# A change to a kernel

A Trainium2 kernel in raw Bass. Each change is traced through the code before it is run; then its result is given, and at the end why.

## The inputs

From the reference program:

~~~python
D_MODEL = 1024
BATCH = 1
SEQ = 2048
DEPTH = 1
HEAD_DIM = 64
W_A = D_MODEL // 4
W_B = D_MODEL // 2
W_C = D_MODEL // 4
NH_A = W_A // HEAD_DIM
NH_B = W_B // HEAD_DIM
NG_C = 4
G_C = W_C // NG_C
N_HEADS_TOTAL = NH_A + NH_B + W_C // HEAD_DIM
MIX_WIDTH = W_A + W_B + W_C
IN_COLS = 2 * W_A + 3 * W_B + W_C
CHUNK = 128
SB_BLOCK = 128
POOL_WINDOWS = (2, 4, 8, 16)
D_FF = ((8 * D_MODEL // 3) + 127) // 128 * 128
CONV_WIDTH = 3
EPS = 1e-6
kernel_name = "hybrid_sgu_stickbreak_pool_convffn"
_drawn_inputs = setup_inputs
def setup_inputs(seed: int = 0) -> dict:
    key = jax.random.key(seed)
    ks = jax.random.split(key, 16)
    f32 = jnp.float32
    def nrm(k, shape, scale):
        return jax.random.normal(k, shape, f32) * scale
    return {
        "x": nrm(ks[0], (BATCH, SEQ, D_MODEL), 1.0),
        "norm1_g": 1.0 + nrm(ks[1], (DEPTH, D_MODEL), 0.05),
        "w_in": nrm(ks[2], (DEPTH, D_MODEL, IN_COLS), D_MODEL ** -0.5),
        "sgu_norm_g": 1.0 + nrm(ks[3], (DEPTH, W_A), 0.05),
        "sgu_w": nrm(ks[4], (DEPTH, NH_A, CHUNK, CHUNK), 0.05),
        "sgu_b": 1.0 + nrm(ks[5], (DEPTH, NH_A, CHUNK), 0.05),
        "pool_w": nrm(ks[6], (DEPTH, NG_C, G_C, G_C), G_C ** -0.5),
        "pool_scale": 1.0 + nrm(ks[7], (DEPTH, W_C), 0.05),
        "mix_norm_g": 1.0 + nrm(ks[8], (DEPTH, MIX_WIDTH), 0.05),
        "w_o": nrm(ks[9], (DEPTH, MIX_WIDTH, D_MODEL), MIX_WIDTH ** -0.5),
        "norm2_g": 1.0 + nrm(ks[10], (DEPTH, D_MODEL), 0.05),
        "w_up": nrm(ks[11], (DEPTH, D_MODEL, 2 * D_FF), D_MODEL ** -0.5),
        "conv_w": nrm(ks[12], (DEPTH, CONV_WIDTH, 2 * D_FF), CONV_WIDTH ** -0.5),
        "conv_b": nrm(ks[13], (DEPTH, 2 * D_FF), 0.01),
        "w_down": nrm(ks[14], (DEPTH, D_FF, D_MODEL), D_FF ** -0.5),
        "final_g": 1.0 + nrm(ks[15], (D_MODEL,), 0.05),
    }
def setup_inputs(seed=0):
    import zlib
    import numpy as np
    out = dict(_drawn_inputs(seed))
    spreads = {}
    factors = {'sgu_norm_g': 8.0, 'sgu_b': 7.794, 'pool_scale': 3.039, 'conv_b': 8.0}
    for name, (base, spread) in spreads.items():
        noise = np.random.default_rng([zlib.crc32(name.encode()), seed]).standard_normal(out[name].shape)
        drawn = base * np.exp(spread * noise) if base else spread * noise
        out[name] = __import__('jax').numpy.asarray(drawn.astype(out[name].dtype))
    for name, factor in factors.items():
        out[name] = (out[name] * factor).astype(out[name].dtype)
    return out
~~~

## The kernel

This version passes the check below. Parts that the changes do not touch are left out, as marked.

~~~python
from contextlib import ExitStack
import concourse.bass as bass
# ... lines 3 to 8 stand in the diff
P = 128
S, D = 2048, 1024
KD = D // P
HD, NHB = 64, 8
NHT = 16
NB = S // P
TW = 512
NT = S // TW
BPT = TW // P
DFF = 2816
NF = DFF // P
EPS = 1e-6
FIRST_PIECES = 2
BIG = 1e30
QSCALE = HD ** -0.5
CHUNK_ORDER = [4, 8, 5, 9, 0, 6, 10, 1, 7, 11, 2, 3, 12, 13]
def attention_slots():
    return [(T, c, i, (i + 1) * P if c == T else TW) for T in range(NT) for c in range(T, -1, -1) for i in range(BPT)]
def split_products(pe, out, parts, first=True, last=True):
    n = len(parts)
    for i, (sh, sl, mh, ml) in enumerate(parts):
        pe.matmul(out, sh, mh, start=first and i == 0, stop=False)
        pe.matmul(out, sh, ml, start=False, stop=False)
        mm = pe.matmul(out, sl, mh, start=False, stop=last and i == n - 1)
    return mm
def project_norm(nc, io, mem):
    hT_hi, hT_lo, ident = mem["hT_hi"], mem["hT_lo"], mem["ident"]
    q_chunk, k_chunk = 0, 1
    with ExitStack() as ctx:
        def sb(name, shape, dt=F32):
            return ctx.enter_context(nc.sbuf_tensor("pn_" + name, shape, dt))
# ... lines 40 to 49 left out
        wv_hi = sb("wv_hi", [P, KD, 512], F32R)
        wv_lo = sb("wv_lo", [P, KD, 512], F32R)
        wc_raw = sb("wc_raw", [P, KD, P])
        wc_hi = sb("wc_hi", [P, KD, P], F32R)
        wc_lo = sb("wc_lo", [P, KD, P], F32R)
        chunk_hi, chunk_lo = ([own[:], old[:, 0:2].rearrange("p a (b c) -> p (a b) c", c=P)]
                              for own, old in ((wc_hi, wv_hi), (wc_lo, wv_lo)))
        staged = sb("staged", [P, 2, 2 * TW])
        v_out = [staged[:, n].rearrange("s (h a e) -> s h a e", h=NHB, a=2) for n in range(2)]
        qk_out = [staged[:, n].rearrange("c (a t) -> c a t", a=2) for n in range(2)]
        turned = [ctx.enter_context(nc.psum_tensor(f"pn_turned{i}", [P, TW], F32)) for i in range(4)]
# ... lines 61 to 69 left out
        turned_done, turned_high, turned_split = sem("turned_done"), sem("turned_high"), sem("turned_split")
# ... lines 71 to 75 left out
        def _(sp):
# ... lines 77 to 82 left out
            for k in range(KD):
# ... lines 84 to 90 left out
            sp.dma_start(wc_raw[:], io["w_chunks"][q_chunk]).then_inc(wc_loaded, 16)
            for b in range(NB):
# ... lines 93 to 95 left out
                sp.dma_start(io["v_hbm"][:, b // BPT, :, b % BPT, :].rearrange("h s e -> s h e"),
                             staged[:, b % 2].rearrange("s (h a) -> s h a", h=NHB)).then_inc(stored[b % 2], 16)
                if b == 1:
                    sp.wait_ge(wc_split, 1)
                    sp.dma_start(wc_raw[:], io["w_chunks"][k_chunk]).then_inc(wc_loaded, 16)
            for n in range(NQK):
                dst = io["q_hbm"] if n < NT else io["k_hbm"]
                cols = slice(n % NT * TW, (n % NT + 1) * TW)
                sp.wait_ge(prod_split, NB + n + 1)
                sp.dma_start(dst[:, 0:P, cols].rearrange("a c t -> c a t"),
                             staged[:, n % 2].rearrange("c (a t) -> c a t", a=2)).then_inc(stored[n % 2], 16)
            for slot in range(2):
                sp.wait_ge(stored[slot], 16 * (NB + NQK) // 2)
        @block.gpsimd
        def _(pool):
            pool.memset(ident[:], 0.0).then_inc(ident_zero, 1)
            pool.wait_ge(ident_zero, 1)
            pool.affine_select(out=ident[:], in_=ident[:], compare_op=ALU.not_equal, fill=1.0, base=0,
# ... lines 114 to 119 left out
            for k in range(KD):
# ... lines 121 to 125 left out
                pool.tensor_tensor(wv_lo[:, k], wv_raw[:, k % 2], wv_hi[:, k].bitcast(F32), ALU.subtract).then_inc(wv_split, 1)
            def split_chunk(n):
# ... lines 128 to 130 left out
                pool.tensor_tensor(chunk_lo[n], wc_raw[:], chunk_hi[n].bitcast(F32), ALU.subtract).then_inc(wc_split, 1)
# ... lines 132 to 138 left out
        def _(act):
            for b in range(NB + 2):
                if b < NB:
                    act.wait_ge(x_loaded[b % 2], 16 * (b // 2 + 1))
                    if b >= 2:
                        act.wait_ge(turned_done, 2 * (b - 1))
                    act.activation(xn[:, b % 2], x_in[:, b % 2], ACT.Square, accum_out=sumsq[:, b:b + 1]).then_inc(sumsq_done, 1)
                if 1 <= b <= NB:
                    for n in (2 * (b - 1), 2 * (b - 1) + 1):
                        act.wait_ge(turned_done, n + 1)
                        dst = hT_hi[:, 4 * (n % 2):4 * (n % 2) + 4, (b - 1) * P:b * P]
                        act.activation(dst, turned[n % 4][:].rearrange("p (k t) -> p k t", k=4), ACT.Copy).then_inc(turned_high, 1)
                if b >= 2:
# ... lines 152 to 155 left out
                    act.activation(v_out[n % 2][:, :, 0, :].bitcast(F32R), prod[n % 2][:].rearrange("p (h e) -> p h e", h=NHB),
                                   ACT.Copy).then_inc(prod_high, 1)
            for n in range(NQK):
                act.wait_ge(prod_done, NB + n + 1)
                act.wait_ge(stored[n % 2], 16 * ((NB + n) // 2))
                act.activation(qk_out[n % 2][:, 0].bitcast(F32R), prod[n % 2][:], ACT.Copy,
                               scale=QSCALE if n < NT else 1.0).then_inc(prod_high, 1)
        @block.vector
        def _(dve):
            dve.wait_ge(gain_loaded, 16)
            for b in range(NB + 2):
                if b < NB:
                    dve.wait_ge(sumsq_done, b + 1)
                    dve.tensor_scalar(meansq[:, b:b + 1], sumsq[:, b:b + 1], 1.0 / D, EPS, ALU.mult, ALU.add).then_inc(meansq_done, 1)
                    dve.wait_ge(rstd_done, b + 1)
                    dve.scalar_tensor_tensor(out=xn[:, b % 2], in0=x_in[:, b % 2], scalar=rstd[:, b:b + 1], in1=gain[:],
                                             op0=ALU.mult, op1=ALU.mult).then_inc(xn_done, 1)
                if 1 <= b <= NB:
                    for n in (2 * (b - 1), 2 * (b - 1) + 1):
                        dve.wait_ge(turned_high, n + 1)
                        ks = slice(4 * (n % 2), 4 * (n % 2) + 4)
                        dve.tensor_tensor(hT_lo[:, ks, (b - 1) * P:b * P], turned[n % 4][:].rearrange("p (k t) -> p k t", k=4),
                                          hT_hi[:, ks, (b - 1) * P:b * P].bitcast(F32), ALU.subtract).then_inc(turned_split, 1)
                if b >= 2:
                    n = b - 2
                    dve.wait_ge(prod_high, n + 1)
                    dve.tensor_tensor(v_out[n % 2][:, :, 1, :].bitcast(F32R), prod[n % 2][:].rearrange("p (h e) -> p h e", h=NHB),
                                      v_out[n % 2][:, :, 0, :], ALU.subtract).then_inc(prod_split, 1)
            for n in range(NQK):
                dve.wait_ge(prod_high, NB + n + 1)
                dve.scalar_tensor_tensor(out=qk_out[n % 2][:, 1].bitcast(F32R), in0=prod[n % 2][:], scalar=QSCALE if n < NT else 1.0,
                                         in1=qk_out[n % 2][:, 0], op0=ALU.mult, op1=ALU.subtract).then_inc(prod_split, 1)
        @block.tensor
        def _(pe):
            pe.wait_ge(ident_ready, 1)
            def turn(b):
                pe.wait_ge(xn_done, b + 1)
                for n in (2 * b, 2 * b + 1):
                    if n >= 4:
                        pe.wait_ge(turned_split, n - 3)
                    for j in range(4):
                        k = 4 * (n % 2) + j
                        mm = pe.transpose(turned[n % 4][:, j * P:(j + 1) * P], xn[:, b % 2, k * P:(k + 1) * P], ident[:])
                    mm.then_inc(turned_done, 1)
            turn(0)
            turn(1)
            for b in range(NB):
                if b == 0:
                    pe.wait_ge(wv_split, KD)
                pe.wait_ge(turned_split, 2 * b + 2)
                if b >= 2:
                    pe.wait_ge(prod_split, b - 1)
                ts = slice(b * P, (b + 1) * P)
                split_products(pe, prod[b % 2][:], [(hT_hi[:, k, ts], hT_lo[:, k, ts], wv_hi[:, k], wv_lo[:, k])
                                                    for k in range(KD)]).then_inc(prod_done, 1)
                if b + 2 < NB:
                    turn(b + 2)
            for n in range(NQK):
                T = n % NT
                pe.wait_ge(wc_split, n // NT + 1)
                pe.wait_ge(prod_split, NB + n - 1)
                ts = slice(T * TW, (T + 1) * TW)
                split_products(pe, prod[n % 2][:], [(chunk_hi[n // NT][:, k], chunk_lo[n // NT][:, k], hT_hi[:, k, ts],
                                                     hT_lo[:, k, ts]) for k in range(KD)]).then_inc(prod_done, 1)
def attend(nc, io, mem):
    hT_hi, hT_lo, ident = mem["hT_hi"], mem["hT_lo"], mem["ident"]
# ... lines 222 to 235 stand in the diff
    def ends_tile(s):
        _, c, i, _ = HEAD[s % PER_HEAD]
        return c == 0 and i == BPT - 1
    def tile_number(s):
        return sum(ends_tile(r) for r in range(s))
    with ExitStack() as ctx:
        def sb(name, shape, dt=F32):
            return ctx.enter_context(nc.sbuf_tensor("at_" + name, shape, dt))
        def sem(name):
            return ctx.enter_context(nc.semaphore("at_" + name))
# ... lines 246 to 253 stand in the diff
        k_t = sb("k_t", [P, 2, TW], F32R)
# ... lines 255 to 268 stand in the diff
        scan_done, weight_done, carry_done = sem("scan_done"), sem("weight_done"), sem("carry_done")
        turned_done, turned_high, turned_split = sem("turned_done"), sem("turned_high"), sem("turned_split")
# ... lines 271 to 276 stand in the diff
                body(p)
            body(3)
        def has(p, s):
            return s < PER_PAIR and not (isinstance(p, int) and p == 0 and s < 0)
        def last(p):
            return isinstance(p, int) and p == 3
        block = ctx.enter_context(nc.Block())
        @block.sync
        def _(sp):
            def load_q(p, e, T):
                slot = T % 2
                for a in (1, 0):
                    for half in range(2):
                        sp.dma_start(q_t[half * HD:(half + 1) * HD, slot, a].bitcast(F32),
                                     io["q_hbm"][a, bass.ds(p * P + e * HD, HD), T * TW:(T + 1) * TW]).then_inc(q_loaded[slot], 16)
            def load_k(p, g):
                T, c, _, _ = HEAD[BPT * g % PER_HEAD]
                e = g // GROUPS
                for half in (1, 0):
                    sp.dma_start(k_t[half * HD:(half + 1) * HD, g % 2].bitcast(F32),
                                 io["k_hbm"][half, bass.ds(p * P + e * HD, HD), c * TW:(c + 1) * TW]).then_inc(k_loaded[g % 2], 16)
            def load_v(p, g):
                T, c, _, _ = HEAD[BPT * g % PER_HEAD]
                sp.dma_start(v_t[:, g % 2].bitcast(F32).rearrange("s j e -> s (j e)"),
                             io["v_hbm"][bass.ds(2 * p + g // GROUPS, 1), c].rearrange("h s j e -> s (h j e)")).then_inc(v_loaded[g % 2], 16)
            def store_y(p, s):
                e, T = s % PER_PAIR // PER_HEAD, HEAD[s % PER_HEAD][0]
                head = 2 * p + e if s >= 0 else 2 * p - 1
                sp.wait_ge(y_copied, p * 8 + tile_number(s) + 1 if s >= 0 else p * 8)
                sp.dma_start(io["o_hbm"][bass.ds(head, 1), :, T * TW:(T + 1) * TW].rearrange("h e t -> (h e) t"), y_out[:]).then_inc(y_stored, 16)
            def store_fill(p, f):
                sp.wait_ge(fill_split, p * NFILL + f + 1)
                cols = slice(f % NT * TW, (f % NT + 1) * TW)
                if last(p) or f // NT == 2:
                    row = p + (f // NT if last(p) else 0)
                    sp.dma_start(io["ap_hbm"][bass.ds(row, 1), :, cols].rearrange("n c t -> (n c) t"), staged[:, 0]).then_inc(fill_stored, 16)
                else:
                    dst = io["q_hbm"] if f // NT == 0 else io["k_hbm"]
                    sp.dma_start(dst[:, bass.ds(p * P + P, P), cols].rearrange("a c t -> c a t"), staged[:]).then_inc(fill_stored, 16)
            def pair(p):
                for g in range(2 * GROUPS):
                    s = BPT * g
                    T = HEAD[s % PER_HEAD][0]
                    if is_diag(s) and not (last(p) and s // PER_HEAD == 1 and T == NT - 1):
                        e, T1 = (s // PER_HEAD, T + 1) if T < NT - 1 else (s // PER_HEAD + 1, 0)
                        if has(p, s - 1):
                            sp.wait_ge(scores_done, p * PER_PAIR + s)
                        if e == 2:
                            sp.wait_ge(fill_stored, p * (NFILL * 16) + 8 * 16)
                        load_q(p, e, T1)
                    if not (last(p) and g == 2 * GROUPS - 1):
# ... lines 328 to 347 stand in the diff
            sp.dma_start(w_raw[:], io["w_chunks"][2]).then_inc(w_loaded, 16)
            pairs(sp, pair)
            store_y(3, PER_PAIR - 1)
            sp.wait_ge(y_stored, 16 * NHB * NT)
            sp.wait_ge(fill_stored, 16 * 4 * NFILL)
        @block.gpsimd
        def _(pool):
            pool.memset(y_out[:, 0:P], 0.0).then_inc(mask_zero, 1)
            pool.wait_ge(mask_zero, 1)
            pool.affine_select(out=y_out[:, 0:P], in_=y_out[:, 0:P], compare_op=ALU.is_gt, fill=-BIG, base=0,
                               pattern=[[-1, P]], channel_multiplier=1).then_inc(mask_set, 1)
            def pair(p):
                for s in range(PER_PAIR):
                    _, _, i, w = HEAD[s % PER_HEAD]
# ... lines 362 to 370 stand in the diff
            def pair(p):
                for s in range(PER_PAIR + (TURN_LAG if last(p) else 0)):
                    if s < PER_PAIR:
                        _, _, i, w = HEAD[s % PER_HEAD]
# ... lines 375 to 391 stand in the diff
                        n0 = r % BPT * P if is_diag(r) else 0
                        at = p * PER_PAIR + r
                        act.wait_ge(turned_done, at + 1)
                        if has(p, r - 2):
                            act.wait_ge(av_done, at - 1)
                        act.activation(att_hi[:, r % 2, n0:TW], turned[r % 2][:, n0:TW], ACT.Copy).then_inc(turned_high, 1)
# ... lines 398 to 426 stand in the diff
                        if not (isinstance(p, int) and p == 0 and tiles == 0):
                            dve.wait_ge(y_stored, (p * 8 + tiles) * 16)
                        dve.tensor_copy(y_out[:], y_acc[:]).then_inc(y_copied, 1)
                    for f in range(NFILL):
# ... lines 431 to 442 stand in the diff
                        dve.wait_ge(turned_high, p * PER_PAIR + r + 1)
# ... lines 444 to 463 stand in the diff
            def scores(p, s):
                T, _, i, w = HEAD[s % PER_HEAD]
                g = s // BPT
                if i == 0:
                    pe.wait_ge(k_loaded[g % 2], 32 * (p * GROUPS + g // 2 + 1))
# ... lines 469 to 481 stand in the diff
                if j == 0:
                    pe.wait_ge(weight_done, p * PER_PAIR + r + BPT)
                if has(p, r - 2):
# ... lines 485 to 491 stand in the diff
                n0 = j * P if is_diag(r) else 0
                pe.wait_ge(turned_split, p * PER_PAIR + r + 1)
                if j == 0:
                    pe.wait_ge(v_loaded[g % 2], 16 * (p * GROUPS + g // 2 + 1))
                starts = is_diag(r) and j == 0
                if starts:
                    tiles = tile_number(r)
                    if not (isinstance(p, int) and p == 0 and tiles == 0):
                        pe.wait_ge(y_copied, p * 8 + tiles)
                v = v_t[:, g % 2, j]
                pe.matmul(y_acc[:, n0:TW], v, att_hi[:, r % 2, n0:TW], start=starts, stop=False)
                pe.matmul(y_acc[:, n0:TW], v, att_lo[:, r % 2, n0:TW], start=False,
                          stop=ends_tile(r % PER_PAIR)).then_inc(av_done, 1)
            def project(p, s):
                for f in range(NFILL):
                    part = s - FILL_START[f]
                    if not 0 <= part < FILL_STEPS:
                        continue
                    w, T = f // NT, f % NT
# ... lines 511 to 524 stand in the diff
                for s in range(PER_PAIR + (AV_LAG if last(p) else 0)):
                    if s < PER_PAIR:
                        scores(p, s)
                    if has(p, s - TURN_LAG):
                        turn(p, s - TURN_LAG)
                    if has(p, s - AV_LAG):
                        multiply_v(p, s - AV_LAG)
                    if s < PER_PAIR:
                        project(p, s)
            pe.wait_ge(mask_ready, 1)
            pairs(pe, pair)
HALO = 16
POOL_WINDOWS = (2, 4, 8, 16)
def mix(nc, io, mem):
    ident = mem["ident"]
    with ExitStack() as ctx:
        def sb(name, shape, dt=F32):
            return ctx.enter_context(nc.sbuf_tensor("mx_" + name, shape, dt))
        def sem(name):
            return ctx.enter_context(nc.semaphore("mx_" + name))
        def sem2(name):
            return [sem(name + "0"), sem(name + "1")]
        wo_raw = mem["wo_raw"]
        wo_hi, wo_lo = sb("wo_hi", [P, KD, D], F32R), sb("wo_lo", [P, KD, D], F32R)
# ... lines 549 to 553 left out
        yT_hi, yT_lo = sb("yT_hi", [P, 2, KD, P], F32R), sb("yT_lo", [P, 2, KD, P], F32R)
        xn = sb("xn", [P, D])
        h_out = sb("h_out", [P, 2, 2, KD, P])
# ... lines 557 to 569 left out
        gelu_turned, y_b, small = (ctx.enter_context(nc.psum_tensor("mx_" + n, [P, TW], F32)) for n in ("gelu_turned", "y_b", "small"))
        turned = ctx.enter_context(nc.psum_tensor("mx_turned", [P, 2, TW], F32))
# ... lines 572 to 585 left out
        def pipeline(engine, slot, start, end):
            for b in range(start, 4):
                slot(b // 2, b % 2)
            with engine.Fori(2, 6) as i:
                slot(i, 0)
                slot(i, 1)
            for b in range(12, end + 1):
                slot(b // 2, b % 2)
# ... lines 594 to 600 left out
        WO_SHARE = {(-2, 1): range(0, 3), (-1, 0): range(3, 6), (-1, 1): range(6, KD)}
        block = ctx.enter_context(nc.Block())
        @block.sync
        def _(sp):
            def tokens(k):
                return bass.ds(k * P, P)
# ... lines 607 to 609 left out
            def load_p(k, q):
                if early(k):
                    src, dst = io["ap_hbm"][4:6, :, 0:P], p_t[:, q, :, HALO:HALO + P]
                else:
                    src, dst = io["ap_hbm"][4:6, :, bass.ds(k * P - HALO, HALO + P)], p_t[:, q]
# ... lines 615 to 617 left out
            def load_for_ffn_up():
                for half in range(2):
                    sp.dma_start(mem["w_raw"][:, half], io["w_up"][0, half].rearrange("c k m -> c (k m)")).then_inc(mem["w_loaded"][half], 16)
                for q in range(2):
                    sp.wait_ge(h_stored[q], 32 * BPT // 2)
                for piece in range(FIRST_PIECES):
                    ks = slice(piece * KD // FIRST_PIECES, (piece + 1) * KD // FIRST_PIECES)
                    for a in range(2):
                        sp.dma_start(mem["first_tile"][:, a, ks].bitcast(F32), io["h2_hbm"][a, ks, :, 0:TW].rearrange("k c t -> c k t")).then_inc(mem["first_loaded"][piece], 16)
            def slot(i, parity):
# ... lines 628 to 663 left out
            for g in range(4):
                rows = slice(g % 2 * HD, g % 2 * HD + HD)
# ... lines 666 to 670 left out
            pipeline(sp, slot, -3, NB + 1)
# ... lines 672 to 675 left out
        def _(pool):
# ... lines 677 to 682 left out
            def add_windows(k, h, q):
                tok, p = p_t[:, q], HALO + P
                lo, hi = slice(0, HD), slice(HD, P)
# ... lines 686 to 706 left out
            def slot(i, parity):
# ... lines 708 to 717 left out
                if at:
                    inverse_root(y_stat, ymean_done, ystd_done, at[0])
                    pool.wait_ge(yn_done, at[0] + 1)
                    pool.tensor_tensor(y_t[:, at[2]], y_t[:, at[2]], mix_g[:], ALU.mult).then_inc(yg_done, 1)
            pool.wait_ge(halo_zero, 2)
            pipeline(pool, slot, -3, NB + 1)
        @block.scalar
        def _(act):
            def slot(i, parity):
# ... lines 727 to 731 left out
                if at:
                    k, h, q = at
                    for n in range(2):
# ... lines 735 to 737 left out
                        act.activation(h_out[:, q, 0, 4 * n:4 * n + 4].bitcast(F32R),
                                       turned[:, n].rearrange("p (k t) -> p k t", k=4), ACT.Copy).then_inc(hT_high, 1)
                at = stage(i, parity, 2)
                if at:
# ... lines 742 to 745 left out
                    act.activation(y_t[:, q, 256:768], y_b[:], ACT.Copy).then_inc(yb_copied, 1)
# ... lines 747 to 759 left out
                if at:
                    k, h, q = at
                    for n in range(2):
# ... lines 763 to 765 left out
                        act.activation(yT_hi[:, q, 4 * n:4 * n + 4], turned[:, n].rearrange("p (k t) -> p k t", k=4),
                                       ACT.Copy).then_inc(yT_high, 1)
# ... lines 768 to 771 left out
                if isinstance(i, int) and (i, parity) in WO_SHARE:
                    for k in WO_SHARE[i, parity]:
                        act.wait_ge(wo_loaded[k // 4], 16)
                        act.activation(wo_hi[:, k], wo_raw[:, k], ACT.Copy).then_inc(wo_high, 1)
            pipeline(act, slot, -3, NB + 1)
        @block.vector
        def _(dve):
            dve.tensor_copy(two_ident[0:HD], ident[0:HD, 0:HD]).then_inc(const_ready, 1)
            dve.tensor_copy(two_ident[HD:P], ident[HD:P, HD:P]).then_inc(const_ready, 1)
            dve.wait_ge(const_loaded, 16 * N_CONST)
            def mean_plus_eps(stat, n, done):
                dve.tensor_scalar(stat[:, 1], stat[:, 0], 1.0 / n, EPS, ALU.mult, ALU.add).then_inc(done, 1)
# ... lines 784 to 787 left out
            def add_residual(k, h, q, n):
                cols = slice(n * TW, (n + 1) * TW)
# ... lines 790 to 792 left out
                dve.tensor_tensor(x_t[:, q, cols], proj[:, n], x_t[:, q, cols], ALU.add).then_inc(x2_done, 1)
            def slot(i, parity):
# ... lines 795 to 798 left out
                if at:
                    k, h, q = at
                    for n in range(2):
                        dve.wait_ge(hT_high, k * 2 + n + 1)
                        dve.tensor_tensor(h_out[:, q, 1, 4 * n:4 * n + 4].bitcast(F32R), turned[:, n].rearrange("p (k t) -> p k t", k=4),
                                          h_out[:, q, 0, 4 * n:4 * n + 4], ALU.subtract).then_inc(hT_split, 1)
                if heads:
# ... lines 806 to 811 left out
                    dve.tensor_tensor(mean[:], window[:], (inv_first if early(k) else inv_rest)[:], ALU.mult).then_inc(mean_done, 1)
# ... lines 813 to 815 left out
                    dve.tensor_tensor(pooled[:], mean[:], p_t[:, q, :, HALO:HALO + P], ALU.subtract).then_inc(pooled_done, 1)
                    dve.wait_ge(vstd_done, k + 1)
                    dve.tensor_tensor(per_head(v_n[:], 4), per_head(gelu_turned[:, 256:512], 4), spread(v_stat[:, 2], 4), ALU.mult).then_inc(vn_done, 1)
# ... lines 819 to 821 left out
                if heads:
                    dve.wait_ge(vn_done, k + 1)
                    dve.tensor_tensor(v_g[:], v_n[:], sgu_g[:], ALU.mult).then_inc(vg_done, 1)
                if second_norm:
                    k, h, q = second_norm
                    dve.wait_ge(xstd_done, k + 1)
                    dve.scalar_tensor_tensor(out=xn[:], in0=x_t[:, q], scalar=x_stat[:, 2], in1=norm2_g[:],
                                             op0=ALU.mult, op1=ALU.mult).then_inc(xn_done, 1)
# ... lines 830 to 833 left out
                if at:
                    k, h, q = at
                    for n in range(2):
                        dve.wait_ge(yT_high, k * 2 + n + 1)
                        dve.tensor_tensor(yT_lo[:, q, 4 * n:4 * n + 4], turned[:, n].rearrange("p (k t) -> p k t", k=4),
                                          yT_hi[:, q, 4 * n:4 * n + 4].bitcast(F32), ALU.subtract).then_inc(yT_split, 1)
                if heads:
# ... lines 841 to 843 left out
                    dve.tensor_tensor(y_t[:, q, 768:1024], small[:, 256:512], pool_scale[:], ALU.mult)
                    dve.wait_ge(sb_done, k + 1)
                    dve.wait_ge(yb_copied, k + 1)
                    dve.tensor_tensor(y_t[:, q, 0:256], s_b[:], gelu_turned[:, 0:256], ALU.mult).then_inc(y_done, 1)
# ... lines 848 to 852 left out
                    dve.tensor_tensor(per_head(y_t[:, q], NHT), per_head(y_t[:, q], NHT), spread(y_stat[:, 2], NHT), ALU.mult).then_inc(yn_done, 1)
# ... lines 854 to 859 left out
        def _(pe):
            def project(k, q, n):
# ... lines 862 to 867 left out
                cols = slice(n * TW, (n + 1) * TW)
                split_products(pe, proj[:, n], [(yT_hi[:, q, c], yT_lo[:, q, c], wo_hi[:, c, cols], wo_lo[:, c, cols])
                                                for c in range(KD)]).then_inc(proj_done, 1)
            def turn(src, done):
                for n in range(2):
                    for j in range(4):
                        c = 4 * n + j
                        mm = pe.transpose(turned[:, n, j * P:(j + 1) * P], src[:, c * P:(c + 1) * P], ident[:])
                    mm.then_inc(done, 1)
            def slot(i, parity):
# ... lines 878 to 888 left out
                if at:
# ... lines 890 to 896 left out
                    for j in range(2):
                        mm = pe.matmul(small[:, 256 + j * P:256 + (j + 1) * P], pooled[:, j], pool_w[:, j], start=True, stop=True)
# ... lines 899 to 903 left out
                if at:
# ... lines 905 to 908 left out
                    for j in range(4):
                        mm = pe.transpose(gelu_turned[:, j * P:(j + 1) * P], a_t[:, q, j], ident[:])
# ... lines 911 to 914 left out
                    for j in range(NHB):
                        mm = pe.matmul(y_b[:, j * HD:(j + 1) * HD], o_t[:, q, j], two_ident[:], start=True, stop=True)
# ... lines 917 to 928 left out
def ffn_up(nc, io, mem):
    with ExitStack() as ctx:
        def sb(name, shape, dt=F32):
            return ctx.enter_context(nc.sbuf_tensor("up_" + name, shape, dt))
# ... lines 933 to 936 left out
        w_raw = mem["w_raw"][:].rearrange("c n (k m) -> c n k m", k=KD)
        w_hi, w_lo = sb("w_hi", [P, 2, KD, P], F32R), sb("w_lo", [P, 2, KD, P], F32R)
# ... lines 939 to 944 left out
        w_loaded, first_loaded, gated_stored = mem["w_loaded"], mem["first_loaded"], mem["gated_stored"]
        w_high, w_split = sem("w_high"), sem("w_split")
# ... lines 947 to 949 left out
        LAST = NF - 1
        def tile_cols(T, back=0):
# ... lines 952 to 954 left out
        def _(sp):
# ... lines 956 to 978 left out
        def _(pool):
            def split(c, half):
                pool.wait_ge(w_high, c * 2 + half + 1)
                pool.tensor_tensor(w_lo[:, half], w_raw[:, half], w_hi[:, half].bitcast(F32), ALU.subtract).then_inc(w_split, 1)
            def gate(c):
# ... lines 984 to 1003 left out
        def _(act):
# ... lines 1005 to 1009 left out
            def last_tap(c, half):
# ... lines 1011 to 1013 left out
                act.activation(z_c[:, half], z[half][:], ACT.Identity, bias=per_channel(c, half, 3),
                               scale=per_channel(c, half, 2)).then_inc(tap2_done, 1)
# ... lines 1016 to 1031 left out
            for half in range(2):
                for T in range(NT):
                    act.wait_ge(z_done[half], LAST * NT + T + 1)
                    act.activation(z_c[:, half, tile_cols(T)], z[half][:, tile_cols(T)], ACT.Identity, bias=per_channel(LAST, half, 3),
                                   scale=per_channel(LAST, half, 2)).then_inc(tap2_done, 1)
# ... lines 1037 to 1040 left out
        def _(dve):
            def taps(c, half, n, cols):
                for tap, done, ready in ((1, tap1_done, tap2_done), (0, conv_done, tap1_done)):
                    back = 2 - tap
# ... lines 1045 to 1057 left out
        def _(pe):
            def product(half, T):
                cols = slice(T * TW, (T + 1) * TW)
# ... lines 1061 to 1082 left out
def ffn_down(nc, io, mem):
    with ExitStack() as ctx:
        def sb(name, shape, dt=F32):
            return ctx.enter_context(nc.sbuf_tensor("dn_" + name, shape, dt))
# ... lines 1087 to 1090 left out
        w_first, w_rest = mem["w_raw"], sb("w_rest", [P, NF - 2, D])
        w_hi, w_lo = sb("w_hi", [P, 2, D], F32R), sb("w_lo", [P, 2, D], F32R)
# ... lines 1093 to 1099 left out
        acc = [ctx.enter_context(nc.psum_tensor(f"dn_acc{j}", [P, D], F32)) for j in range(BPT)]
        w_loaded, g_loaded, gated_stored = mem["down_loaded"], mem["g_loaded"], mem["gated_stored"]
# ... lines 1102 to 1106 left out
        HEAD = 4
# ... lines 1108 to 1124 left out
        def _(sp):
# ... lines 1126 to 1150 left out
        def _(pool):
# ... lines 1152 to 1169 left out
        def _(act):
# ... lines 1171 to 1195 left out
        def _(dve):
# ... lines 1197 to 1227 left out
        def _(pe):
            def step(T, n, q, start, stop):
                pe.wait_ge(split_done, n * 2 + 2)
                for j in range(BPT):
# ... lines 1232 to 1234 left out
                    for half in range(2):
                        cols = slice(half * TW, (half + 1) * TW)
                        mm = split_products(pe, acc[j][:, cols], [(g_hi[:, q, t], g_lo[:, q, t], w_hi[:, q, cols], w_lo[:, q, cols])],
# ... lines 1238 to 1253 left out
def build(nc, io, upto=5):
    def hbm(name, shape):
        io[name] = nc.dram_tensor(name, shape, F32, kind="Internal").ap()
# ... lines 1257 to 1264 left out
    with ExitStack() as ctx:
        mem = {"ident": ctx.enter_context(nc.sbuf_tensor("ident", [P, P], F32))}
        with ExitStack() as front:
            for n in ("hT_hi", "hT_lo"):
                mem[n] = front.enter_context(nc.sbuf_tensor(n, [P, KD, S], F32R))
# ... lines 1270 to 1274 left out
        with nc.sbuf_tensor("wo_raw", [P, KD, D], F32) as mem["wo_raw"]:
            pass
        for n, shape, dt in (("first_tile", [P, 2, KD, TW], F32R), ("w_raw", [P, 2, D], F32), ("g_raw", [P, 2, TW], F32), ("gated", [P, S], F32)):
            mem[n] = ctx.enter_context(nc.sbuf_tensor(n, shape, dt))
        mem["w_loaded"] = [sem("w_up_loaded0"), sem("w_up_loaded1")]
# ... lines 1280 to 1324 left out
    io = {n: nc.dram_tensor(f"in_{n}", v.shape, F32, kind="ExternalInput").ap() for n, v in arrays.items()}
# ... lines 1326 to 1329 left out
~~~

## The check

Each version is built for the chip and then run in the instruction-level simulator with its race detector on. The run must end, and the outputs must be finite and agree with the reference within bounds. A version can fail by a data race, a semaphore race, a deadlock, NaN or inf, wrong values, a read of memory that it has not written, or a refusal by the build. The simulator fills memory that was never written with NaN and refuses most reads of bytes that still belong to an earlier tile.

## Change 1, to the kernel above

~~~diff
--- before.py
+++ after.py
@@ -3,6 +3,7 @@
 from concourse import mybir
 F32 = mybir.dt.float32
 F32R = mybir.dt.float32r
+BF16 = mybir.dt.bfloat16
 ACT = mybir.ActivationFunctionType
 ALU = mybir.AluOpType
 AX_X = mybir.AxisListType.X
@@ -222,14 +223,23 @@
     HEAD = attention_slots()
     PER_HEAD, PER_PAIR = len(HEAD), 2 * len(HEAD)
     GROUPS = PER_HEAD // BPT
-    TURN_LAG, AV_LAG, OUT_LAG = 5, 7, 8
+    TURN_LAG, AV_LAG = 7, 9
     NFILL = 12
-    FILL_START = [2 + f * (PER_PAIR - 2) // NFILL for f in range(NFILL)]
     FILL_STEPS = 6
     MM_PER_STEP = 3 * KD // FILL_STEPS
-    SPLIT_HIGH, SPLIT_LOW, SPLIT_AFTER = [10, 37, 79], [12, 39, 79], [-4, 4, 12]
-    CHUNK_SLOT = [0, 1, 0]
-    LOAD_RAW = [1, 4, 11]
+    CHUNK_START = [1, 28, 55]
+    FILL_START = [CHUNK_START[f // NT] + f % NT * FILL_STEPS for f in range(NFILL)]
+    SPLIT = [25, 52, 79]
+    LOAD_RAW = [1, 8, 15]
+    Z_RING, W_RING = 3, 3
+    def before_in_ring(n, ring, length):
+        return n - ring if n >= ring else n - length + (length - 1 - n) // ring * ring
+    RINGED = [g for g in range(2 * GROUPS) if g % GROUPS]
+    def group_before(g):
+        if g % GROUPS == 0:
+            return g - GROUPS
+        n = RINGED.index(g) - W_RING
+        return RINGED[n] if n >= 0 else RINGED[n] - 2 * GROUPS
     def is_diag(s):
         T, c, _, _ = HEAD[s % PER_HEAD]
         return c == T
@@ -246,8 +256,8 @@
         def bank(name):
             return ctx.enter_context(nc.psum_tensor("at_" + name, [P, TW], F32))
         keep = sb("keep", [P, BPT, TW + 1])
-        weight = sb("weight", [P, 2 * BPT, TW])
-        product = sb("product", [P, 2, TW + 1])
+        weight = sb("weight", [P, W_RING * BPT, TW])
+        weight_first = sb("weight_first", [P, sum(w for _, _, _, w in HEAD[:BPT])])
         att_hi = sb("att_hi", [P, 2, TW], F32R)
         att_lo = sb("att_lo", [P, 2, TW], F32R)
         q_t = sb("q_t", [P, 2, 2, TW], F32R)
@@ -255,14 +265,14 @@
         v_t = sb("v_t", [P, 2, BPT, 2 * HD], F32R)
         y_out = sb("y_out", [P, TW])
         w_raw = sb("w_raw", [P, KD, P])
-        w_hi = sb("w_hi", [P, 2, KD, P], F32R)
-        w_lo = sb("w_lo", [P, 2, KD, P], F32R)
+        w_hi = sb("w_hi", [P, KD, P], F32R)
+        w_lo = sb("w_lo", [P, KD, P], F32R)
         staged = sb("staged", [P, 2, TW])
-        ident_r = sb("ident_r", [P, P], F32R)
-        mask_r = sb("mask_r", [P, P], F32R)
-        z = [bank(f"z{i}") for i in range(BPT)]
+        mask = sb("mask", [P, P], BF16)
+        ident_bf = ident[:].bitcast(BF16).rearrange("p (n half) -> p n half", half=2)[:, :, 1]
+        z = [bank(f"z{i}") for i in range(Z_RING)]
         turned = [bank(f"turned{i}") for i in range(2)]
-        y_acc, filled = bank("y_acc"), bank("filled")
+        y_acc, filled = bank("y_acc"), [bank(f"filled{i}") for i in range(2)]
         q_loaded, k_loaded, v_loaded = ([sem(f"{n}_loaded{i}") for i in range(2)] for n in "qkv")
         mask_zero, mask_set, mask_ready = sem("mask_zero"), sem("mask_set"), sem("mask_ready")
         scores_done, keep_done, gate_done = sem("scores_done"), sem("keep_done"), sem("gate_done")
@@ -271,6 +281,12 @@
         av_done, y_copied, y_stored = sem("av_done"), sem("y_copied"), sem("y_stored")
         w_loaded, w_high, w_split = sem("w_loaded"), sem("w_high"), sem("w_split")
         fill_done, fill_high, fill_split, fill_stored = sem("fill_done"), sem("fill_high"), sem("fill_split"), sem("fill_stored")
+        def weight_of(s, i, cols):
+            g = s % PER_PAIR // BPT
+            if g % GROUPS == 0:
+                start = sum(w for _, _, _, w in HEAD[:i])
+                return weight_first[:, start + cols.start:start + cols.stop]
+            return weight[:, RINGED.index(g) % W_RING * BPT + i, cols]
         def pairs(engine, body):
             body(0)
             with engine.Fori(1, 3) as p:
@@ -328,20 +344,20 @@
                         if not (isinstance(p, int) and p == 0 and g == 0):
                             sp.wait_ge(scores_done, p * PER_PAIR + s)
                         load_k(p, g + 1)
+                    for w in range(3):
+                        if g == LOAD_RAW[w] and not (last(p) and w == 2):
+                            sp.wait_ge(w_split, p * 3 + w + 1)
+                            sp.dma_start(w_raw[:], io["w_chunks"][bass.ds(p * 3 + w + 3, 1)].rearrange("n c k m -> c (n k) m")).then_inc(w_loaded, 16)
+                    for r in range(-AV_LAG, PER_PAIR):
+                        if ends_tile(r % PER_PAIR) and (r + AV_LAG + 1) // BPT == g and has(p, r):
+                            store_y(p, r)
+                    for f in range(NFILL):
+                        if g == min((FILL_START[f] + FILL_STEPS + 1) // BPT, 2 * GROUPS - 1):
+                            store_fill(p, f)
                     if not (isinstance(p, int) and p == 0 and g < 2):
                         sp.wait_ge(av_done, p * PER_PAIR + s - BPT)
                     if not (isinstance(p, int) and p == 0 and g == 0):
                         load_v(p, g)
-                    for w in range(3):
-                        if g == LOAD_RAW[w] and not (last(p) and w == 2):
-                            sp.wait_ge(w_split, p * 3 + w + 1)
-                            sp.dma_start(w_raw[:], io["w_chunks"][bass.ds(p * 3 + w + 3, 1)].rearrange("n c k m -> c (n k) m")).then_inc(w_loaded, 16)
-                    for f in range(NFILL):
-                        if g == min(-(-(FILL_START[f] + 8) // BPT), 2 * GROUPS - 1):
-                            store_fill(p, f)
-                    for r in range(-BPT, PER_PAIR):
-                        if ends_tile(r % PER_PAIR) and -(-(r + OUT_LAG + 1) // BPT) == g and has(p, r):
-                            store_y(p, r)
             load_q(0, 0, 0)
             load_k(0, 0)
             load_v(0, 0)
@@ -362,9 +378,9 @@
                     at = p * PER_PAIR + s
                     pool.wait_ge(scan_done, at + 1)
                     pool.wait_ge(gate_done, at + 1)
-                    gate = weight[:, s % (2 * BPT), 0:w]
-                    pool.tensor_tensor(gate, product[:, s % 2, 1:w + 1], gate, ALU.mult).then_inc(weight_done, 1)
-                    pool.tensor_copy(keep[:, i, TW:TW + 1], product[:, s % 2, 0:1]).then_inc(carry_done, 1)
+                    gate = weight_of(s, i, slice(0, w))
+                    pool.tensor_tensor(gate, keep[:, i, 1:w + 1], gate, ALU.mult).then_inc(weight_done, 1)
+                    pool.tensor_copy(keep[:, i, TW:TW + 1], keep[:, i, 0:1]).then_inc(carry_done, 1)
             pairs(pool, pair)
         @block.scalar
         def _(act):
@@ -375,17 +391,19 @@
                         at = p * PER_PAIR + s
                         act.wait_ge(scores_done, at + 1)
                         if has(p, s - BPT):
-                            act.wait_ge(scan_done, at - BPT + 1)
-                        act.activation(keep[:, i, 0:w], z[i][:, 0:w], ACT.Sigmoid, scale=-1.0).then_inc(keep_done, 1)
-                        if has(p, s - i - BPT * 2):
-                            act.wait_ge(turned_done, at - i - BPT)
-                        act.activation(weight[:, s % (2 * BPT), 0:w], z[i][:, 0:w], ACT.Sigmoid).then_inc(gate_done, 1)
+                            act.wait_ge(carry_done, at - BPT + 1)
+                        act.activation(keep[:, i, 0:w], z[s % Z_RING][:, 0:w], ACT.Sigmoid, scale=-1.0).then_inc(keep_done, 1)
+                        g = s // BPT
+                        before = group_before(g)
+                        if i == 0 and has(p, before):
+                            act.wait_ge(turned_done, p * PER_PAIR + before * BPT + BPT)
+                        act.activation(weight_of(s, i, slice(0, w)), z[s % Z_RING][:, 0:w], ACT.Sigmoid).then_inc(gate_done, 1)
                     for f in range(8):
                         if s == FILL_START[f] + FILL_STEPS and not last(p):
                             act.wait_ge(fill_done, p * NFILL + f + 1)
                             if has(p, f - 1):
                                 act.wait_ge(fill_stored, (p * NFILL + f) * 16)
-                            act.activation(staged[:, 0].bitcast(F32R), filled[:], ACT.Copy,
+                            act.activation(staged[:, 0].bitcast(F32R), filled[f % 2][:], ACT.Copy,
                                            scale=QSCALE if f < NT else 1.0).then_inc(fill_high, 1)
                     r = s - TURN_LAG
                     if has(p, r):
@@ -398,29 +416,25 @@
             pairs(act, pair)
         @block.vector
         def _(dve):
-            def split_high(n, slot):
+            def split(n):
                 dve.wait_ge(w_loaded, 16 * n)
-                dve.tensor_copy(w_hi[:, slot], w_raw[:]).then_inc(w_high, 1)
-            def split_low(n, slot):
+                dve.tensor_copy(w_hi[:], w_raw[:]).then_inc(w_high, 1)
                 dve.wait_ge(w_high, n)
-                dve.tensor_tensor(w_lo[:, slot], w_raw[:], w_hi[:, slot].bitcast(F32), ALU.subtract).then_inc(w_split, 1)
+                dve.tensor_tensor(w_lo[:], w_raw[:], w_hi[:].bitcast(F32), ALU.subtract).then_inc(w_split, 1)
             def pair(p):
-                for s in range(PER_PAIR + (OUT_LAG + 1 if last(p) else 0)):
+                for s in range(PER_PAIR + (AV_LAG if last(p) else 0)):
                     if s < PER_PAIR:
                         _, _, i, w = HEAD[s % PER_HEAD]
                         at = p * PER_PAIR + s
                         dve.wait_ge(keep_done, at + 1)
-                        if has(p, s - 2):
-                            dve.wait_ge(carry_done, at - 1)
                         if is_diag(s):
-                            dve.memset(product[:, s % 2, w:w + 1], 1.0)
+                            dve.memset(keep[:, i, w:w + 1], 1.0)
                             n = w
                         else:
                             n = w + 1
                         back = keep[:, i, 0:n][:, ::-1]
-                        dve.tensor_tensor_scan(product[:, s % 2, 0:n][:, ::-1], back, back, 1.0,
-                                               ALU.mult, ALU.bypass).then_inc(scan_done, 1)
-                    r = s - OUT_LAG
+                        dve.tensor_tensor_scan(back, back, back, 1.0, ALU.mult, ALU.bypass).then_inc(scan_done, 1)
+                    r = s - AV_LAG
                     if has(p, r) and ends_tile(r % PER_PAIR):
                         dve.wait_ge(av_done, p * PER_PAIR + r + 1)
                         tiles = tile_number(r) if r >= 0 else -1
@@ -431,12 +445,12 @@
                         if s == FILL_START[f] + FILL_STEPS:
                             if f < 8 and not last(p):
                                 dve.wait_ge(fill_high, p * 8 + f + 1)
-                                dve.scalar_tensor_tensor(out=staged[:, 1].bitcast(F32R), in0=filled[:], scalar=QSCALE if f < NT else 1.0,
+                                dve.scalar_tensor_tensor(out=staged[:, 1].bitcast(F32R), in0=filled[f % 2][:], scalar=QSCALE if f < NT else 1.0,
                                                          in1=staged[:, 0], op0=ALU.mult, op1=ALU.subtract).then_inc(fill_split, 1)
                             else:
                                 dve.wait_ge(fill_done, p * NFILL + f + 1)
                                 dve.wait_ge(fill_stored, (p * NFILL + f) * 16)
-                                dve.tensor_copy(staged[:, 0], filled[:]).then_inc(fill_split, 1)
+                                dve.tensor_copy(staged[:, 0], filled[f % 2][:]).then_inc(fill_split, 1)
                     r = s - TURN_LAG
                     if has(p, r):
                         n0 = r % BPT * P if is_diag(r) else 0
@@ -444,20 +458,12 @@
                         dve.tensor_tensor(att_lo[:, r % 2, n0:TW], turned[r % 2][:, n0:TW], att_hi[:, r % 2, n0:TW].bitcast(F32),
                                           ALU.subtract).then_inc(turned_split, 1)
                     for w in range(3):
-                        n = p * 3 + w + 2
-                        if last(p) and w == 2:
-                            continue
-                        if s == SPLIT_HIGH[w]:
-                            if has(p, SPLIT_AFTER[w]):
-                                dve.wait_ge(fill_done, p * NFILL + SPLIT_AFTER[w])
-                            split_high(n, CHUNK_SLOT[(w + 1) % 3])
-                        if s == SPLIT_LOW[w]:
-                            split_low(n, CHUNK_SLOT[(w + 1) % 3])
+                        if s == SPLIT[w] and not (last(p) and w == 2):
+                            dve.wait_ge(fill_done, p * NFILL + (w + 1) * NT)
+                            split(p * 3 + w + 2)
             dve.wait_ge(mask_set, 1)
-            dve.tensor_copy(mask_r[:], y_out[:, 0:P])
-            dve.tensor_copy(ident_r[:], ident[:]).then_inc(mask_ready, 1)
-            split_high(1, CHUNK_SLOT[0])
-            split_low(1, CHUNK_SLOT[0])
+            dve.tensor_copy(mask[:], y_out[:, 0:P]).then_inc(mask_ready, 1)
+            split(1)
             pairs(dve, pair)
         @block.tensor
         def _(pe):
@@ -469,13 +475,15 @@
                     if is_diag(s):
                         tiles = tile_number(s)
                         pe.wait_ge(q_loaded[T % 2], 64 * (p * 4 + tiles // 2 + 1))
-                if has(p, s - BPT):
-                    pe.wait_ge(gate_done, p * PER_PAIR + s - BPT + 1)
+                before = before_in_ring(s, Z_RING, PER_PAIR)
+                if has(p, before):
+                    pe.wait_ge(gate_done, p * PER_PAIR + before + 1)
+                bank = z[s % Z_RING]
                 keys = k_t[:, g % 2, 0:w]
-                pe.matmul(z[i][:, 0:w], q_t[:, T % 2, 0, i * P:(i + 1) * P], keys, start=True, stop=False)
-                mm = pe.matmul(z[i][:, 0:w], q_t[:, T % 2, 1, i * P:(i + 1) * P], keys, start=False, stop=not is_diag(s))
+                pe.matmul(bank[:, 0:w], q_t[:, T % 2, 0, i * P:(i + 1) * P], keys, start=True, stop=False)
+                mm = pe.matmul(bank[:, 0:w], q_t[:, T % 2, 1, i * P:(i + 1) * P], keys, start=False, stop=not is_diag(s))
                 if is_diag(s):
-                    mm = pe.matmul(z[i][:, w - P:w], ident_r[:], mask_r[:], start=False, stop=True)
+                    mm = pe.matmul(bank[:, w - P:w], ident_bf, mask[:], start=False, stop=True)
                 mm.then_inc(scores_done, 1)
             def turn(p, r):
                 j = r % BPT
@@ -485,7 +493,7 @@
                     pe.wait_ge(turned_split, p * PER_PAIR + r - 1)
                 for i in range(j if is_diag(r) else 0, BPT):
                     mm = pe.transpose(turned[r % 2][:, i * P:(i + 1) * P],
-                                      weight[:, (r // BPT % 2) * BPT + i, j * P:(j + 1) * P], ident[:])
+                                      weight_of(r, i, slice(j * P, (j + 1) * P)), ident[:])
                 mm.then_inc(turned_done, 1)
             def multiply_v(p, r):
                 j, g = r % BPT, r // BPT
@@ -511,14 +519,13 @@
                     if part == 0:
                         if T == 0:
                             pe.wait_ge(w_split, p * 3 + w + 1)
-                        if has(p, f - 1):
-                            pe.wait_ge(fill_split, p * NFILL + f)
-                    slot = CHUNK_SLOT[w]
+                        if has(p, f - 2):
+                            pe.wait_ge(fill_split, p * NFILL + f - 1)
                     for m in range(part * MM_PER_STEP, (part + 1) * MM_PER_STEP):
                         k, kind = m // 3, m % 3
-                        wt = (w_hi, w_hi, w_lo)[kind][:, slot, k]
+                        wt = (w_hi, w_hi, w_lo)[kind][:, k]
                         ht = (hT_hi, hT_lo, hT_hi)[kind][:, k, T * TW:(T + 1) * TW]
-                        mm = pe.matmul(filled[:], wt, ht, start=m == 0, stop=m == 3 * KD - 1)
+                        mm = pe.matmul(filled[f % 2][:], wt, ht, start=m == 0, stop=m == 3 * KD - 1)
                     if part == FILL_STEPS - 1:
                         mm.then_inc(fill_done, 1)
             def pair(p):
~~~

### Trace

1. Hunks, in order.
 - BF16 alias added.
 - Constants: `TURN_LAG, AV_LAG = 7, 9`, `OUT_LAG` gone, new fill starts, `SPLIT`, `LOAD_RAW`, ring helpers.
 - Buffers: `weight` has 12 slots, `weight_first` is new, `product` is gone, `w_hi/w_lo` are single, `mask` is bf16, `ident_bf` is a view, `z` has 3 banks and `filled` 2.
 - `weight_of` added.
 - Sync: raw loads and stores move before the `av_done` wait.
 - Pool reads `keep`.
 - ACT waits `carry_done`, and waits for a weight group once.
 - DVE scans in place, and `split` is merged.
 - PE: z ring, bf16 mask matmul, `filled[f % 2]`.

2. Space. PSUM holds 3 + 2 + 1 + 2 = 8 banks. SBUF bytes per partition:
 - keep 8208, weight 24576, weight_first 1280*4 = 5120, att 8192
 - q_t 8192, k_t 4096, v_t 4096, y_out 2048, w_raw 4096
 - w_hi/lo 8192, staged 4096, mask 256

 These sum to 81168. With hT 131072 and ident 512, the total is 212752. The Trainium skill ("SBUF — State Buffer") gives about 208 KiB usable. The margin is small, under 100 bytes, whether or not 8208 is padded to 32. The old total was 212504. It fits on the printed allocations; lines 1270 to 1274 are left out.

3. Mask operands. The upper half of fp32 1.0 is bf16 0x3F80 and of 0.0 is 0, so `ident_bf` is an identity with element step 2. Both operands are bf16, their start is aligned, and the output is fp32 PSUM. -1e30 fits bf16. `ident` is written in the first phase. `mask` is written before `mask_ready`, on which PE waits. Legal and written.

4. z ring. PER_HEAD is 40 and PER_PAIR 80. `before_in_ring(0,3,80)` = -80+78 = -2, slot 78, bank 0. For 1 it is -1, slot 79, bank 1. For 2 it is -78+75 = -3, slot 77, bank 2. For 40 it is 37, bank 1 for both. The wait `gate_done >= p*80 + before + 1` follows both ACT reads of the bank. No PSUM overlap.

5. In-place scan: does any party touch `keep[:, i]` early? ACT at slot s waits `carry_done >= at-3`, so pool's copy for s-4 is complete, along with the multiply before it. DVE waits `keep_done`, which carries that order onward, so both the memset at w and the scan's read of column TW follow the carry write. Slot 0 has w=128: memset column 128, scan 0:128, pool reads 1:129. Slot 3 sets column 512. Slot 8 (non-diagonal, group 2) scans 513 columns starting at the carry. Input and output share one pattern, so each element is read before its own write. The removed wait on `carry_done` is covered through ACT.

6. Pool's multiply reads column TW when w=512, and the next pool copy writes it with no wait. This is write-after-read on one engine. The Trainium skill ("GPSIMD Engine Reference") warns about reads of partitions another core wrote; here each core handles its own 16 partitions and takes up N+1 only after its share of N. The stale read it warns of cannot arise. How the detector treats the pair is not printed; a small doubt stays.

7. Weight ring. RINGED has 18 groups, a multiple of 3. Group 4 waits for group 1, group 11 for 7, group 1 for 17-20 = -3. Group 0 waits for -10, the previous pair's group 10. The count for group 4 is 8: turn(7) runs at PE step 14, and ACT waits at slot 16. The wait at i=0 covers all four rows. `weight_first` starts at 0, 128, 384, 768, and diagonal reads use i>=j, so every column is written. No unwritten read.

8. PE, ACT and DVE lags. PE step s scores s, turns s-7 and multiplies s-9. ACT at s waits turned s-7 and, for the attention buffer, av of s-9, both in PE step s. Inside a pair, and loads apart, that step needs gate s-3, `turned_split` of s-9, which DVE gave at s-2, and at a tile start `y_copied`, which DVE gives at s-1. turn(j=0) needs weights through r+3 = s-4. DVE's last output is r=79 at s=88, inside range(89). The lags leave no cycle.

9. Fills. Starts are 1,7,13,19 / 28,34,40,46 / 55,61,67,73, six steps each, 24 matmuls. Bank f%2 waits for `fill_split` of f-2; for f=0 that is p*12-1, fill 10 of the previous pair. Twelve is even, so parity holds. Splits at 25, 52, 79 wait `fill_done` 4, 8, 12, whose fills end at PE steps 24, 51, 78, so single `w_hi/w_lo` is not overwritten while read. PE then needs the splits at 28, 55 and the next pair's 1. Raw loads at g=1, 8, 15 wait for the previous split and precede the next.

10. Sync order: can a store wait block a load its producer needs? `store_y` falls at g=(r+10)//4: ends 3,11,23,39,43,51,63,79 give 3,5,8,12,13,15,18 and the next pair's 2. For r=3, PE step 12 is group 3, whose k was issued at g=2, and v group 0 is present. For r=43, DVE needs the store of 39, issued at g=12. Fill stores fall at 2,3,5,6,8,10,11,13,15,17,18,19. f11 needs DVE slot 79, group 19, k already loaded. `load_q` at g=16 needs eight fills stored, the last issued at 13.

11. `load_v` waits for av through 4g-5, done at PE step 4g+4, in group g+1. `load_k(p, g+1)` is issued earlier in the same trip. At g=19 this is the next pair's step 0: k for group 20 is issued and q came at g=16. In the last pair PE runs on without scores. At g=0 for p=1, step 4 needs `load_k(p,1)` and q for T=1, both issued first. The v slot overwritten belongs to group g-2, which has finished. No circular wait.

12. Names. `bank` is rebound only locally in `scores`, and no printed line still uses `ident_r`, `mask_r` or `OUT_LAG`. The y copy at s-9 precedes the next tile's start through `y_copied`.

13. No fault is met. The riskiest new access is the in-place `keep`, closed by ACT's `carry_done` wait. The small SBUF margin and the pool pair in step 6 remain the doubts. The forecast is a pass.

Verdict before the run: it passes the check (chance of passing: 80 in 100).

### Result

The version failed with a data race.

~~~text
RaceCondition: Single-core race (core 0)
WRITE(at_keep) without proper synchronization with prior op READ(at_keep) which is Pool instruction #53, but this WRITE is only synchronized with Pool instructions through #46.
Prior Instruction I-2275 :  PL TensorTensor wait:S[at_gate_done]>=4 out=[dt.float32@at_weight_first_set+768:[[1280, 128], [1, 512]]] in=[dt.float32@at_keep_set+1540:[[2052, 128], [1, 512]], dt.float32@at_weight_first_set+768:[[1280, 128], [1, 512]]] op=AluOpType.mult  update:S[at_weight_done]++1
Current Instruction I-2276 :  PL TensorCopy out=[dt.float32@at_keep_set+2051:[[2052, 128], [1, 1]]] in=[dt.float32@at_keep_set+1539:[[2052, 128], [1, 1]]]  update:S[at_carry_done]++1
~~~

## Trying a fix

The prior instruction, I-2275, waits `gate_done` for 4, so this is slot 3: i = 3, w = 512. Its multiply reads `keep` from element 3*513+1 = 1540 through 2051. The current instruction, I-2276, copies element 1539 into 2051, column TW of the same row. The changed multiply operand, `keep[:, i, 1:w + 1]`, set this off: before, it read `product`, which the copy did not write. Both instructions are on Pool, the read is #53, and the write is synchronised only through #46. Step 6 saw the pair but took queue order for enough. With the multiply reading the column that the copy writes, a repair must complete the multiply before the copy. A wait on this slot's `weight_done` does that and keeps the in-place buffer; a wait elsewhere would come after the copy has been issued.

~~~diff
--- before.py
+++ after.py
@@ -381,4 +381,5 @@
                     gate = weight_of(s, i, slice(0, w))
                     pool.tensor_tensor(gate, keep[:, i, 1:w + 1], gate, ALU.mult).then_inc(weight_done, 1)
+                    pool.wait_ge(weight_done, at + 1)
                     pool.tensor_copy(keep[:, i, TW:TW + 1], keep[:, i, 0:1]).then_inc(carry_done, 1)
             pairs(pool, pair)
~~~

At slot `at` Pool has issued `at + 1` multiplies, each adding one to `weight_done`, so the wait is met by its own multiply and cannot hang. The copy then follows the read of column TW, and ACT's `carry_done` wait covers both. No memory is added. Later weight increments follow the wait. The rings, single weight split and load order recount cleanly; a fault hidden after slot 3 is the remaining risk, which makes a pass likely, not certain. Chance of passing: 85 in 100.

The patched version passed the check.

The run confirms that the wait on `weight_done` satisfies the detector, with the in-place `keep` intact; it was not run on a chip. This cures the fault. It gives up the overlap of each copy with the multiply before it, also at w below 512, where column TW is not read. "a wait elsewhere would come after the copy has been issued" holds only while the copy stays where it is. The printed Pool code shows no second such pair.

## Why change 1 failed

The deciding rule comes from the message: adjacent Pool instructions are not ordered for a write after a read, so the second needs a wait that covers the first one's completion, or an explicit drain between them. Before the change, the multiply read `product` and wrote `weight`, neither of which the carry copy wrote.

On a chip, both operands start at partition 0, so the same core handles each partition, and the GPSIMD page has a core take N+1 only after its share of N. Harm is therefore unlikely; not run.

The trace in hindsight. Step 6 found the exact pair, then dismissed it: "The stale read it warns of cannot arise." It answered what the Q7 cores would do, while the check was a race detector that wants a wait. The step itself admitted that the detector's treatment "is not printed", and step 13 kept the pair only as a doubt under a "No fault is met" that was false, while it called the in-place `keep` closed by ACT's `carry_done` wait. That wait orders the ACT rewrite four slots later and says nothing about the multiply against the copy directly behind it.

The printed code gave the warning. The same Pool block waits on its own semaphore between two Pool instructions at `pool.wait_ge(mask_zero, 1)`, and the old multiply and copy shared no bytes that either wrote. The patched version adds a wait of that kind. Recounting the space, ring, fill and store numbers changes none of them.

To carry over. When a change makes an operation work in place, list each pair of Pool instructions that now share bytes which at least one of them writes, write after read included and adjacent or not. For this race detector, require that the later one is ordered after the earlier one's completion, by a wait, through a chain of waits or by an explicit drain, even where both start at the same partition.
